# A change to a kernel

A Trainium2 kernel in Tile. Each change is traced through the code before it is run; then its result is given, and at the end why.

## The inputs

From the reference program:

~~~python
D_MODEL = 1024
BATCH = 1
SEQ = 1024
DEPTH = 2
GRID_W = 64
BLOCK_Q = 128
CHUNK = 128
ROPE_THETA = 10000.0
EPS = 1e-6
A_HEADS = 8
A_KV_HEADS = 2
A_HEAD_DIM = 64
A_WIDTH = A_HEADS * A_HEAD_DIM
A_KV_WIDTH = A_KV_HEADS * A_HEAD_DIM
B_GROUPS = 4
B_GROUP_DIM = 128
B_WIDTH = B_GROUPS * B_GROUP_DIM
M_HEADS = 4
M_HEAD_DIM = 128
M_WIDTH = M_HEADS * M_HEAD_DIM
MEM_LEN = 256
N_BRANCH = 3
BRANCH_WIDTH = 512
IN_SPLITS = (A_WIDTH, A_KV_WIDTH, A_KV_WIDTH, A_WIDTH,
             B_WIDTH, B_WIDTH, B_WIDTH,
             M_WIDTH, M_WIDTH,
             N_BRANCH * D_MODEL)
IN_WIDTH = sum(IN_SPLITS)
kernel_name = "hybrid_gqa_gmlp_memory_encoder"
_first_inputs = setup_inputs
_narrow_inputs = setup_inputs
~~~

The reference program's inputs, by name, type and shape:

~~~text
x: float32 [1, 1024, 1024]
mem: float32 [1, 256, 1024]
norm_g: float32 [2, 1024]
w_in: float32 [2, 1024, 6912]
q_norm_g: float32 [2, 64]
k_norm_g: float32 [2, 64]
sg_ln_g: float32 [2, 512]
sg_ln_b: float32 [2, 512]
w_s: float32 [2, 4, 128, 128]
b_s: float32 [2, 4, 128]
mem_norm_g: float32 [2, 1024]
w_mem_kv: float32 [2, 1024, 1024]
w_br: float32 [2, 3, 512, 1024]
w_out: float32 [2, 1024, 1024]
final_g: float32 [1024]
~~~

## The kernel

This version passes the check below.

~~~python
from contextlib import ExitStack
import concourse.bass as bass
import concourse.tile as tile
from concourse import mybir
from concourse.masks import make_identity
from concourse._compat import with_exitstack
F32 = mybir.dt.float32
F32R = mybir.dt.float32r
AF = mybir.ActivationFunctionType
ALU = mybir.AluOpType
AX = mybir.AxisListType
PSUM = bass.MemoryType.PSUM
P = 128
T = 1024
D = 1024
NT = T // P
KT = D // P
DEPTH = 2
EPS = 1e-6
GRID_W = 64
MEM = 256
NB = 3
IN_W = 6912
Q0, K0, V0, ZA0, UB0, VB0, ZB0, QM0, ZM0, G0 = 0, 512, 640, 768, 1280, 1792, 2304, 2816, 3328, 3840
MOVING = {1: "b11", 2: "b21", 3: "b22", 4: "t4", 5: "t1", 6: "t2", 7: "t3"}
PLACE = {1: -1, 6: 1, 2: 2, 7: 4, 5: 5, 4: 7, 3: 10}
EARLY = 4
AHEAD = 7
LEAD = 3
@with_exitstack
def trunk(ctx, tc, x_in, mem, norm_g, w_in, q_norm_g, k_norm_g, sg_ln_g, sg_ln_b, w_s, b_s,
          mem_norm_g, w_mem_kv, w_br, w_out, final_g, rope_t, out):
    nc = tc.nc
    const = ctx.enter_context(tc.tile_pool(name="const", bufs=1))
    slp = ctx.enter_context(tc.tile_pool(name="slp", bufs=15))
    wp = ctx.enter_context(tc.tile_pool(name="wp", bufs=8))
    rawp = ctx.enter_context(tc.tile_pool(name="rawp", bufs=2))
    b2p = ctx.enter_context(tc.tile_pool(name="b2p", bufs=18))
    sm = ctx.enter_context(tc.tile_pool(name="sm", bufs=4))
    dram = ctx.enter_context(tc.tile_pool(name="dram", bufs=1, space=bass.MemoryType.DRAM))
    ps_t = ctx.enter_context(tc.tile_pool(name="ps_t", bufs=2, space=PSUM))
    ps_m = ctx.enter_context(tc.tile_pool(name="ps_m", bufs=1, space=PSUM))
    def slab(shape=(P, 4, 512), dt=F32R):
        return slp.tile(list(shape), dt, name="s8", tag="s8")
    def wt(shape=(P, 4, 256), dt=F32R):
        return wp.tile(list(shape), dt, name="wt", tag="wt")
    def b2(dt=F32, shape=(P, 512)):
        return b2p.tile(list(shape), dt, name="b2", tag="b2")
    wide = [None]
    def psS(dt=F32):
        return wide[0].tile([P, 1024], dt, name="psS", tag="psS")
    def psB(dt=F32):
        return wide[0].tile([P, 512], dt, name="psB", tag="psB")
    scope = [ctx.enter_context(ExitStack())]
    def banks(n):
        scope[0].close()
        wide[0] = scope[0].enter_context(tc.tile_pool(name="ps%d" % n, bufs=n, space=PSUM, reuse_waits="tile"))
    def psT(dt=F32):
        return ps_t.tile([P, 512], dt, name="psT", tag="psT")
    def psM(dt=F32):
        return ps_m.tile([P, 512], dt, name="psM", tag="psM")
    def psA(dt=F32):
        return ps_m.tile([P, 512], dt, name="psA", tag="psA")
    def f32(ap):
        return ap.bitcast(F32)
    def pe(op):
        tc.stamp_issue_order_token(op.ins, "pe")
    def dma(out, in_):
        nc.sync.dma_start(out=out, in_=in_)
    eye = b2()[:, :P]
    make_identity(nc, eye)
    identr = const.tile([P, P], F32R, name="identr")
    nc.vector.tensor_copy(identr, eye)
    ident = f32(identr)
    mhalf = const.tile([P, 8], F32, name="mhalf")
    nc.vector.memset(mhalf, -0.5)
    def dt_(name, shape):
        return dram.tile(list(shape), F32, name=name)
    x_mid = dt_("x_mid", (T, D))
    def mm3(ps, sh, sl, mh, ml, start, stop, skip=False):
        pe(nc.tensor.matmul(ps, sh, mh, start=start, stop=False, skip_group_check=skip))
        pe(nc.tensor.matmul(ps, sh, ml, start=False, stop=False, skip_group_check=skip))
        pe(nc.tensor.matmul(ps, sl, mh, start=False, stop=stop, skip_group_check=skip))
    def turn(out, in_, idn=None):
        pe(nc.tensor.transpose(out, in_, ident if idn is None else idn))
    def split(h, l, src, scale=None, lo=None):
        lo = lo or nc.vector
        if scale is None:
            nc.scalar.copy(h, src)
            lo.tensor_tensor(out=l, in0=src, in1=f32(h), op=ALU.subtract)
        else:
            nc.scalar.activation(h, src, AF.Copy, scale=scale)
            return nc.vector.scalar_tensor_tensor(out=l, in0=src, scalar=scale, in1=f32(h),
                                                  op0=ALU.mult, op1=ALU.subtract)
    def rstd_of(ss, n, width):
        r = sm.tile([P, n], F32, name="rstd", tag="rstd%d" % n)
        with tc.high_priority(offset=300):
            nc.gpsimd.tensor_scalar(out=r, in0=ss, scalar1=1.0 / width, scalar2=EPS, op0=ALU.mult, op1=ALU.add)
            nc.gpsimd.tensor_tensor(out=r, in0=r, in1=mhalf[:, :n], op=ALU.pow)
        return r
    def rms_rows(x, gb, out=None):
        dump = wt((P, D), F32)
        ss = sm.tile([P, 1], F32, name="ss", tag="ss1")
        nc.scalar.activation(dump, x, AF.Square, accum_out=ss)
        r = rstd_of(ss, 1, D)
        nc.vector.scalar_tensor_tensor(out=x if out is None else out, in0=x, scalar=r, in1=gb, op0=ALU.mult, op1=ALU.mult)
    def fetch(src, c0, ncol, nk=KT, k0=0):
        raw = rawp.tile([P, nk, ncol], F32, name="raw", tag="raw")
        dma(raw, src[k0 * P:(k0 + nk) * P, c0:c0 + ncol].rearrange("(k p) n -> p k n", p=P))
        return raw
    def split_w(raw, lo=None):
        w = wt([P, 2] + [int(n) for n in raw.shape[1:]])
        tc.stamp_issue_order_token(nc.scalar.copy(w[:, 0], raw).ins, "cast")
        (lo or nc.gpsimd).tensor_tensor(out=w[:, 1], in0=raw, in1=f32(w[:, 0]), op=ALU.subtract)
        return w[:, 0], w[:, 1]
    kv_d = [dt_("kv_d%d" % l, (4, P, 4, MEM)) for l in range(DEPTH)]
    raw_kv = []
    wanted = [(l, n) for l in range(DEPTH) for n in range(4)]
    def get_kv():
        if wanted:
            l, n = wanted.pop(0)
            raw_kv.append(fetch(w_mem_kv[l], n * 256, 256))
    def memory(l):
        gb = wt((P, D), F32)
        rows = slab((P, 2, D), F32)
        dma(rows[:, 0], mem[0, :P])
        dma(gb, mem_norm_g[l].partition_broadcast(P))
        dma(rows[:, 1], mem[0, P:2 * P])
        yield
        for mt in range(2):
            rms_rows(rows[:, mt], gb)
        mTh, mTl = slab((P, KT, MEM)), slab((P, KT, MEM))
        for mt in range(2):
            for i in range(2):
                pt = psT()
                for j in range(4):
                    turn(pt[:, j * P:(j + 1) * P], rows[:, mt, (4 * i + j) * P:(4 * i + j + 1) * P])
                m = slice(mt * P, (mt + 1) * P)
                k = slice(4 * i, 4 * i + 4)
                split(mTh[:, k, m], mTl[:, k, m], pt.rearrange("p (k t) -> p k t", k=4))
        yield
        for n in range(4):
            raw = raw_kv.pop(0)
            get_kv()
            W = [split_w(raw[:, i:i + 2], nc.vector if i % 4 else nc.gpsimd) for i in range(0, KT, 2)]
            for j in range(2):
                ps = psB()[:, :256]
                c = slice(j * P, (j + 1) * P)
                for kt in range(KT):
                    wh, wl = W[kt // 2]
                    if n < 2:
                        mm3(ps, wh[:, kt % 2, c], wl[:, kt % 2, c], mTh[:, kt], mTl[:, kt], kt == 0, kt == KT - 1)
                    else:
                        mm3(ps, mTh[:, kt, c], mTl[:, kt, c], wh[:, kt % 2], wl[:, kt % 2], kt == 0, kt == KT - 1)
                s = b2(F32R, (P, 2, 256))
                split(s[:, 0], s[:, 1], ps)
                if n < 2:
                    dma(kv_d[l][2 * n + j, :, :2].rearrange("p a m -> p a m"), f32(s))
                else:
                    for h in range(2):
                        dma(kv_d[l][2 * (n - 2) + h, :, 2:, c], f32(s[:, :, h * P:(h + 1) * P]))
            yield
    class Tokens:
        def __init__(self):
            self.ops = {}
            self.later = []
        def get(self, name):
            if name not in self.ops:
                self.ops[name] = slab(), slab()
            return self.ops[name]
        def rest(self):
            return [z[2] for z in sorted(self.later, key=lambda z: (("t3", "t1", "t4").index(z[0]), z[1]))]
        def put(self, y, tt):
            c = slice((tt % 4) * P, (tt % 4 + 1) * P)
            pts = []
            for i in range(2):
                pt = (psM, psA)[i]() if tt % 2 else psT()
                for j in range(4):
                    turn(pt[:, j * P:(j + 1) * P], y[:, (4 * i + j) * P:(4 * i + j + 1) * P])
                pts.append(pt.rearrange("p (k t) -> p k t", k=4))
            if tt < 4:
                for i, name in enumerate(("b11", "b21")):
                    h, l = self.get(name)
                    split(h[:, :, c], l[:, :, c], pts[i])
                return
            four = (P, 4, P)
            tensor = nc.vector.tensor_tensor
            b12 = b2(F32, four)
            nc.scalar.copy(b12, pts[0])
            h, l = self.get("b22")
            split(h[:, :, c], l[:, :, c], pts[1])
            t1, t2, t3, t4 = (b2(F32, four) for _ in range(4))
            b11, b21 = (tuple(f32(z)[:, :, c] for z in self.get(n)) for n in ("b11", "b21"))
            tensor(out=t3, in0=pts[1], in1=b12, op=ALU.subtract)
            tensor(out=t1, in0=b12, in1=b11[0], op=ALU.subtract)
            tensor(out=t1, in0=t1, in1=b11[1], op=ALU.subtract)
            tensor(out=t2, in0=pts[1], in1=t1, op=ALU.subtract)
            h, l = self.get("t2")
            split(h[:, :, c], l[:, :, c], t2, lo=nc.gpsimd if tt < NT - 1 else nc.vector)
            tensor(out=t4, in0=b21[0], in1=t2, op=ALU.subtract)
            tensor(out=t4, in0=t4, in1=b21[1], op=ALU.add)
            def part(name, t):
                def step():
                    h, l = self.get(name)
                    split(h[:, :, c], l[:, :, c], t, lo=nc.gpsimd if tt % 2 else nc.vector)
                self.later.append((name, tt, step))
            for name, t in (("t3", t3), ("t1", t1), ("t4", t4)):
                part(name, t)
    def combos(quad):
        a11, a12, a21, a22 = (quad(j, k) for j in range(2) for k in range(2))
        tensor = nc.vector.tensor_tensor
        def part():
            return b2(F32, (P, 4, P))
        def rest():
            s1, s2 = part(), part()
            tensor(out=s1, in0=a21, in1=a22, op=ALU.add)
            tensor(out=s2, in0=s1, in1=a11, op=ALU.subtract)
            yield 6, split_w(s2)
            s3 = part()
            tensor(out=s3, in0=a11, in1=a21, op=ALU.subtract)
            yield 7, split_w(s3)
            s4 = part()
            tensor(out=s4, in0=a12, in1=s2, op=ALU.subtract)
            yield 5, split_w(s1)
            yield 4, split_w(a22)
            yield 3, split_w(s4)
        return a11, a12, rest()
    zbank = [0]
    class Block:
        def __init__(self, use):
            self.use = use
        def product(self, p, w, h):
            def mm(ps, start):
                for k in range(4):
                    mm3(ps, w[0][:, k], w[1][:, k], h[0][:, k], h[1][:, k], start and k == 0, k == 3, skip=True)
            def add(ps, t, o):
                with tc.high_priority(offset=400):
                    nc.vector.tensor_tensor(out=o, in0=ps, in1=t, op=ALU.add)
            if p == 1:
                self.X = psB()
                mm(self.X, True)
                self.c1 = b2()
                with tc.high_priority(offset=400):
                    nc.scalar.copy(self.c1, self.X)
            elif p == 6:
                self.Y = psB()
                mm(self.Y, True)
                self.u2 = b2()
                add(self.Y, self.c1, self.u2)
            elif p == 2:
                mm(self.X, False)
                self.use(0, 0, self.X, True)
            elif p == 7:
                mm(self.Y, False)
                self.u3 = b2()
                add(self.Y, self.c1, self.u3)
            elif p == 5:
                zbank[0] = 1 - zbank[0]
                self.Z = psM() if zbank[0] else psA()
                mm(self.Z, True)
                add(self.Z, self.u3, self.u3)
                self.use(1, 1, self.u3, False)
            elif p == 4:
                mm(self.Y, False)
                add(self.Y, self.c1, self.c1)
                self.use(1, 0, self.c1, False)
            else:
                mm(self.Z, False)
                add(self.Z, self.u2, self.u2)
                self.use(0, 1, self.u2, False)
    def half(th):
        return slice(th * 512, (th + 1) * 512)
    class Layer:
        def __init__(self, l):
            def d(name, *shape):
                return dt_(f"{name}{l}", shape)
            self.l = l
            self.proj = d("proj_d", 10, P, T)
            self.uz = d("uz_d", 4, P, T)
            self.za = d("za_d", 4, P, T)
            self.zm = d("zm_d", 4, P, T)
            self.qm = d("qm_d", 4, P, 2, T)
            self.g = d("g_d", 3 * KT, P, T)
            self.yb = d("yb_d", 4, P, 2, T)
            self.k = d("k_d", 2, P, 2, T)
            self.v = d("v_d", P, 2, NT, P)
            self.qs = d("qs_d", 2, NT, P, 512)
    def blocks(L):
        def silu2(z):
            t = b2()
            nc.scalar.activation(t, z, AF.Tanh, scale=0.5)
            nc.vector.scalar_tensor_tensor(out=t, in0=t, scalar=1.0, in1=z, op0=ALU.add, op1=ALU.mult)
            return t
        def keep(dst):
            def use(j, th, z, bank):
                if bank:
                    t = b2()
                    nc.scalar.copy(t, z)
                    z = t
                dma(dst[j][:, half(th)], z)
            return use
        def gate(dst):
            def use(j, th, z, bank):
                dma(dst[j][:, half(th)], silu2(z))
            return use
        def both(dst):
            got = {}
            def use(j, th, z, bank):
                got[j, th] = z
                if (0, th) in got and (1, th) in got:
                    a = silu2(got[1, th])
                    u = got[0, th]
                    (nc.gpsimd if th else nc.vector).tensor_tensor(out=a, in0=a, in1=u, op=ALU.mult)
                    dma(dst[:, half(th)], a)
            return use
        def parts(dst):
            def use(j, th, z, bank):
                h, lo = b2(F32R), b2(F32R)
                split(h, lo, z, lo=nc.vector if bank else nc.gpsimd)
                dma(dst[j][:, 0, half(th)], f32(h))
                dma(dst[j][:, 1, half(th)], f32(lo))
            return use
        def logit(dst):
            def use(j, th, z, bank):
                t = b2() if bank else z
                nc.scalar.activation(t, z, AF.Tanh, scale=0.5)
                dma(dst[j][:, half(th)], t)
            return use
        out = [(K0, V0, keep(L.proj[4:6]))]
        out += [(Q0 + i * 256, Q0 + i * 256 + P, keep(L.proj[2 * i:2 * i + 2])) for i in range(2)]
        out += [(UB0 + f * P, ZB0 + f * P, both(L.uz[f])) for f in range(4)]
        out += [(VB0 + i * 256, VB0 + i * 256 + P, keep(L.proj[6 + 2 * i:8 + 2 * i])) for i in range(2)]
        out += [(ZA0 + i * 256, ZA0 + i * 256 + P, gate(L.za[2 * i:2 * i + 2])) for i in range(2)]
        out += [(QM0 + i * 256, QM0 + i * 256 + P, parts(L.qm[2 * i:2 * i + 2])) for i in range(2)]
        out += [(ZM0 + i * 256, ZM0 + i * 256 + P, gate(L.zm[2 * i:2 * i + 2])) for i in range(2)]
        out += [(G0 + i * 256, G0 + i * 256 + P, logit(L.g[2 * i:2 * i + 2])) for i in range(12)]
        return out
    def in_proj(L, H, between, side, closing):
        todo = blocks(L)
        n = len(todo)
        seq = [(b + j, p) for b in range(0, EARLY, 2) for p in (1, 2) for j in range(2)]
        seq += [(b + j, p) for b in range(0, EARLY, 2) for p in (6, 7, 5, 4, 3) for j in range(2)]
        seq += sorted(((b, p) for b in range(EARLY, n) for p in PLACE), key=lambda z: 7 * z[0] + PLACE[z[1]])
        state = [Block(use) for _, _, use in todo]
        src = w_in[L.l]
        loads = [(todo[b][0], todo[b + 1][0]) for b in range(0, EARLY, 2)] + [z[:2] for z in todo]
        raws, rests, ops = [], {}, {}
        def get_raw():
            if loads:
                cols = loads.pop(0)
                raw = rawp.tile([P, KT, 2, P], F32, name="raw", tag="raw")
                if cols[1] == cols[0] + P:
                    dma(raw.rearrange("p k j n -> p k (j n)"), src[:, cols[0]:cols[0] + 2 * P].rearrange("(k p) n -> p k n", p=P))
                else:
                    for j, c in enumerate(cols):
                        dma(raw[:, :, j], src[:, c:c + P].rearrange("(k p) n -> p k n", p=P))
                raws.append(raw)
        def quad(raw):
            return lambda j, k: raw[:, 4 * k:4 * k + 4, j]
        def operand(b, p):
            if b < EARLY and p < 3:
                o = split_w(quad(raws[0])(b % 2, p - 1), nc.vector if p == 2 else nc.gpsimd)
                if b % 2 and p == 2:
                    raws.pop(0)
                    get_raw()
                return o
            if b not in rests:
                rests[b] = combos(quad(raws.pop(0)))
            if p < 3:
                return split_w(rests[b][p - 1])
            q, o = next(rests[b][2])
            assert q == p
            if p == 4:
                get_raw()
            return o
        get_raw()
        get_raw()
        made = 0
        running = []
        for i, (b, p) in enumerate(seq):
            while made < min(i + 1 + AHEAD, len(seq)):
                ops[seq[made]] = operand(*seq[made])
                made += 1
            state[b].product(p, ops.pop((b, p)), H.get(MOVING[p]))
            between(i)
            while side and side[0][0] <= i:
                running.append([i, side.pop(0)[1]])
            if i == len(seq) - 8:
                closing()
            for r in [r for r in running if r[0] <= i][:2]:
                m = next(r[1], None)
                if m is None:
                    running.remove(r)
                else:
                    r[0] = i + m
        assert not running and not side
    class Rope:
        def __init__(self, v, tab, nh, tt, out, sq):
            self.v, self.nh, self.out, self.sq = v, nh, out, sq
            self.cos, self.sin = tab[:, 0, tt], tab[:, 1, tt]
        def heads(self, t):
            return t.rearrange("p (h d) -> p h d", h=self.nh)
        def begin(self):
            nc.scalar.activation(self.sq, self.v, AF.Square)
            nc.vector.tensor_tensor(out=self.heads(self.out), in0=self.heads(self.v),
                                    in1=self.cos.unsqueeze(1).broadcast_to([P, self.nh, 64]), op=ALU.mult)
        def turn(self):
            nh = self.nh
            ss = sm.tile([P, nh], F32, name="ssq", tag="ssq%d" % nh)
            nc.vector.tensor_reduce(out=ss, in_=self.heads(self.sq), axis=AX.X, op=ALU.add)
            self.r = rstd_of(ss, nh, 64)
            v5 = self.v.rearrange("p (h a s f) -> p h a s f", h=nh, a=2, s=2)
            o5 = self.sq.rearrange("p (h a s f) -> p h a s f", h=nh, a=2, s=2)
            s5 = self.sin.rearrange("p (a s f) -> p a s f", a=2, s=2)
            for s in range(2):
                nc.vector.tensor_tensor(out=o5[:, :, :, s], in0=v5[:, :, :, 1 - s],
                                        in1=s5[:, :, s].unsqueeze(1).broadcast_to([P, nh, 2, 16]), op=ALU.mult)
            nc.vector.tensor_tensor(out=self.out, in0=self.out, in1=self.sq, op=ALU.add)
        def end(self):
            t3 = self.heads(self.out)
            nc.vector.tensor_tensor(out=t3, in0=t3, in1=self.r.unsqueeze(2).broadcast_to([P, self.nh, 64]), op=ALU.mult)
            return t3
    def rope_table(tab, gb, cs, scale):
        nc.vector.scalar_tensor_tensor(out=tab[:, 0], in0=cs[:, 0], scalar=scale, in1=gb.unsqueeze(1).broadcast_to([P, NT, 64]),
                                       op0=ALU.mult, op1=ALU.mult)
        g5 = gb.rearrange("p (a s f) -> p a s f", a=2, s=2)
        c5 = cs[:, 1].rearrange("p t (a s f) -> p t a s f", a=2, s=2)
        o5 = tab[:, 1].rearrange("p t (a s f) -> p t a s f", a=2, s=2)
        for a in range(2):
            for s in range(2):
                nc.vector.scalar_tensor_tensor(out=o5[:, :, a, s], in0=c5[:, :, a, s], scalar=scale,
                                               in1=g5[:, a, 1 - s].unsqueeze(1).broadcast_to([P, NT, 16]), op0=ALU.mult, op1=ALU.mult)
    tabs = [None]
    def tables(l):
        cs = wt((P, 2, NT, 64), F32)
        dma(cs, rope_t)
        t = b2()
        gains = [t[:, i * 64:(i + 1) * 64] for i in range(2)]
        dma(gains[0], k_norm_g[l].partition_broadcast(P))
        dma(gains[1], q_norm_g[l].partition_broadcast(P))
        yield 2
        tab = slab((P, 2, 2, NT, 64), F32)
        rope_table(tab[:, 0], gains[0], cs, 1.0)
        rope_table(tab[:, 1], gains[1], cs, 0.125)
        tabs[0] = tab[:, 0], tab[:, 1]
    def qkv(L, tt):
        t = slice(tt * P, (tt + 1) * P)
        qt, kt = b2(F32, (P, 4, P)), b2(F32, (P, 2, P))
        dma(qt, L.proj[0:4, :, t].rearrange("f p t -> p f t"))
        dma(kt, L.proj[4:6, :, t].rearrange("f p t -> p f t"))
        yield 4
        pt = psT()
        for f in range(2):
            turn(pt[:, f * P:(f + 1) * P], kt[:, f])
        kr = b2()
        nc.scalar.copy(kr[:, :256], pt[:, :256])
        pt = psT()
        for f in range(4):
            turn(pt[:, f * P:(f + 1) * P], qt[:, f])
        qr = b2()
        nc.scalar.copy(qr, pt)
        yield 1
        v = kr[:, P:2 * P].rearrange("p (g d) -> p g d", g=2)
        vs = b2(F32R, (P, 2, 2, 64))
        nc.scalar.copy(vs[:, :, 0], v)
        tabk, tabq = tabs[0]
        tmp = b2()
        k = Rope(kr[:, :P], tabk, 2, tt, tmp[:, :P], tmp[:, P:2 * P])
        q = Rope(qr, tabq, 8, tt, b2(), b2())
        k.begin()
        q.begin()
        yield 1
        nc.vector.tensor_tensor(out=vs[:, :, 1], in0=v, in1=f32(vs[:, :, 0]), op=ALU.subtract)
        dma(L.v[:, :, tt], f32(vs).rearrange("p g s d -> p g (s d)"))
        q.turn()
        k.turn()
        yield 1
        q, k = q.end(), k.end()
        yield 1
        ks = b2(F32R, (P, 2, 2, 2, 64))
        for s in range(2):
            nc.scalar.copy(ks[:, :, 0, s], k)
        qs = [b2(F32R, (P, 4, 2, 64)) for _ in range(2)]
        for g in range(2):
            nc.scalar.copy(qs[g][:, :, 0], q[:, 4 * g:4 * g + 4])
        yield 1
        for s in range(2):
            nc.vector.tensor_tensor(out=ks[:, :, 1, s], in0=k, in1=f32(ks[:, :, 0, s]), op=ALU.subtract)
        for g in range(2):
            nc.vector.tensor_tensor(out=qs[g][:, :, 1], in0=q[:, 4 * g:4 * g + 4], in1=f32(qs[g][:, :, 0]), op=ALU.subtract)
        yield 1
        pt = psT(F32R)
        for g in range(2):
            for i in range(2):
                turn(pt[:, (2 * g + i) * P:(2 * g + i + 1) * P], ks[:, g, i].rearrange("p s d -> p (s d)"), identr)
        o = b2(F32R)
        nc.scalar.copy(o, f32(pt))
        for g in range(2):
            dma(L.k[g, :, :, t], f32(o[:, g * 256:(g + 1) * 256]).rearrange("p (i t) -> p i t", i=2))
        yield 1
        for g in range(2):
            pt = psT(F32R)
            for h in range(4):
                turn(pt[:, h * P:(h + 1) * P], qs[g][:, h].rearrange("p s d -> p (s d)"), identr)
            o = b2(F32R)
            nc.scalar.copy(o, f32(pt))
            dma(L.qs[g, tt], f32(o))
    spat = [None]
    def spatial_consts(l):
        c = slab((P, 2048), F32)
        gbb = c[:, :1024].rearrange("p (i n) -> p i n", i=2)
        dma(gbb[:, 0], sg_ln_g[l].partition_broadcast(P))
        dma(gbb[:, 1], sg_ln_b[l].partition_broadcast(P))
        w = b2(F32, (P, 4, P))
        dma(w, w_s[l].rearrange("g p q -> p g q"))
        bs = b2(F32, (P, 4, P))
        dma(bs, b_s[l].partition_broadcast(P))
        yield 2
        pt = psT()
        for g in range(4):
            turn(pt[:, g * P:(g + 1) * P], w[:, g])
        wsT = wt((P, 4, 2, P))
        split(wsT[:, :, 0], wsT[:, :, 1], pt.rearrange("p (g q) -> p g q", g=4))
        spat[0] = gbb, wsT, bs
    def spatial(L, tt):
        t = slice(tt * P, (tt + 1) * P)
        vt, uz = b2(F32, (P, 4, P)), b2(F32, (P, 4, P))
        dma(vt, L.proj[6:10, :, t].rearrange("f p t -> p f t"))
        dma(uz, L.uz[:, :, t].rearrange("f p t -> p f t"))
        yield 4
        gbb, wsT, bs = spat[0]
        v = psT()
        for f in range(4):
            turn(v[:, f * P:(f + 1) * P], vt[:, f])
        st = sm.tile([P, 6], F32, name="st", tag="st")
        nc.vector.bn_stats(st, v)
        mv = sm.tile([P, 2], F32, name="mv", tag="mv")
        nc.vector.bn_aggr(mv, st)
        vn = b2()
        nc.vector.tensor_scalar(out=vn, in0=v, scalar1=mv[:, 0:1], scalar2=None, op0=ALU.subtract)
        r = rstd_of(mv[:, 1:2], 1, 1)
        yield 1
        nc.vector.scalar_tensor_tensor(out=vn, in0=vn, scalar=r, in1=gbb[:, 0], op0=ALU.mult, op1=ALU.mult)
        nc.vector.tensor_tensor(out=vn, in0=vn, in1=gbb[:, 1], op=ALU.add)
        yield 1
        vh, vl = b2(F32R), b2(F32R)
        nc.scalar.copy(vh, vn)
        yield 1
        nc.vector.tensor_tensor(out=vl, in0=vn, in1=f32(vh), op=ALU.subtract)
        yield 1
        m = b2(F32, (P, 4, P))
        for j in range(2):
            mx = psT()
            for g in range(2):
                c = slice((2 * j + g) * P, (2 * j + g + 1) * P)
                o = mx[:, g * 256:(g + 1) * 256]
                pe(nc.tensor.matmul(o, vh[:, c], wsT[:, 2 * j + g], start=True, stop=False))
                pe(nc.tensor.matmul(o[:, :P], vl[:, c], wsT[:, 2 * j + g, 0], start=False, stop=True))
            mx = mx.rearrange("p (g s q) -> p g s q", g=2, s=2)
            mj = m[:, 2 * j:2 * j + 2]
            nc.vector.tensor_tensor(out=mj, in0=mx[:, :, 1], in1=bs[:, 2 * j:2 * j + 2], op=ALU.add)
            nc.vector.tensor_tensor(out=mj, in0=mx[:, :, 0], in1=mj, op=ALU.add)
        nc.vector.tensor_tensor(out=m, in0=m, in1=uz, op=ALU.mult)
        yield 1
        y = b2(F32R, (P, 4, P)), b2(F32R, (P, 4, P))
        nc.scalar.activation(y[0], m, AF.Copy, scale=0.5)
        yield 1
        nc.vector.scalar_tensor_tensor(out=y[1], in0=m, scalar=0.5, in1=f32(y[0]), op0=ALU.mult, op1=ALU.subtract)
        for i in range(2):
            dma(L.yb[:, :, i, t].rearrange("f p t -> p f t"), f32(y[i]))
    def branch(L, n, y, merged, bank=psM, done=lambda d, th: None):
        first = n == 1
        closed = []
        raws = [fetch(w_br[L.l, n], 0, 512, 4)]
        W = {}
        def pieces(d0):
            if d0 < KT and d0 not in W:
                for j in range(2):
                    W[d0 + j] = split_w(raws[d0 // 4][:, :, (d0 % 4 + j) * P:(d0 % 4 + j + 1) * P])
        pieces(0)
        yield
        raws.append(fetch(w_br[L.l, n], 512, 512, 4))
        order = [(d0, th) for d0 in range(0, KT, 2) for th in range(2)]
        if not first:
            order.sort(key=lambda z: z[1])
        for d0, th in order:
            if th or not first:
                pieces(d0 + 2)
            for d in (d0, d0 + 1):
                wh, wl = W[d]
                t = b2()
                dma(t, L.g[n * KT + d][:, half(th)])
                up = bank()
                for kt in range(4):
                    mm3(up, wh[:, kt], wl[:, kt], y[th][0][:, kt], y[th][1][:, kt], kt == 0, kt == 3)
                    if kt < 3:
                        yield
                if first and len(merged) == d0 // 2:
                    merged.append(slab((P, 2, T), F32))
                m = merged[d0 // 2][:, d % 2, half(th)]
                o = m if first else t
                with tc.high_priority(offset=200):
                    op = nc.vector.scalar_tensor_tensor(out=o, in0=t, scalar=1.0, in1=up, op0=ALU.add, op1=ALU.mult)
                if n == 0:
                    tc.stamp_issue_order_token(op.ins, "merge")
                if not first:
                    nc.gpsimd.tensor_tensor(out=m, in0=m, in1=t, op=ALU.add)
                closed.append((d, th))
                if len(closed) > 2:
                    done(*closed.pop(0))
                yield
        for z in closed:
            done(*z)
    def cross(L, after):
        kv = []
        def heads(i):
            s = slab((P, 2, 4, MEM))
            dma(f32(s), kv_d[L.l][2 * i:2 * i + 2].rearrange("h p a m -> p h a m"))
            kv.extend((s[:, 0], s[:, 1]))
        sc = P ** -0.5
        units = [(h, th) for th in range(2) for h in range(4)]
        y = []
        ps = {}
        def load(h, th):
            q = b2(F32R), b2(F32R)
            for i in range(2):
                dma(f32(q[i]), L.qm[h][:, i, half(th)])
            return q
        def scores(i, qh, ql):
            h, th = units[i]
            S = psS()
            for i0 in range(2):
                pair = [(slice(j * P, (j + 1) * P), S[:, j * MEM:(j + 1) * MEM]) for j in (i0, i0 + 2)]
                for t, o in pair:
                    pe(nc.tensor.matmul(o, qh[:, t], kv[h][:, 0], start=True, stop=False))
                    pe(nc.tensor.matmul(o, qh[:, t], kv[h][:, 1], start=False, stop=False))
                for t, o in pair:
                    pe(nc.tensor.matmul(o, ql[:, t], kv[h][:, 0], start=False, stop=True))
            nm = sm.tile([P, 4], F32, name="nm4", tag="nm4")
            nc.vector.tensor_reduce(out=nm, in_=S.rearrange("p (i m) -> p i m", i=4), axis=AX.X, op=ALU.max, negate=True)
            nc.vector.tensor_scalar(out=nm, in0=nm, scalar1=sc, scalar2=None, op0=ALU.mult)
            p = ps[i] = wt((P, T), F32)
            sums = sm.tile([P, 4], F32, name="sums4", tag="sums4")
            for j in range(4):
                o = slice(j * MEM, (j + 1) * MEM)
                nc.scalar.activation(p[:, o], S[:, o], AF.Exp, bias=nm[:, j:j + 1], scale=sc, accum_out=sums[:, j:j + 1])
            nc.vector.reciprocal(sums, sums)
            for j in range(4):
                o = slice(j * MEM, (j + 1) * MEM)
                nc.gpsimd.tensor_scalar(out=p[:, o], in0=p[:, o], scalar1=sums[:, j:j + 1], scalar2=1.0, op0=ALU.mult, op1=ALU.mult)
        def turned(i):
            p = ps.pop(i)
            parts = []
            for mt in range(2):
                pt = psT()
                for j in range(4):
                    turn(pt[:, j * P:(j + 1) * P], p[:, j * MEM + mt * P:j * MEM + (mt + 1) * P])
                parts.append((b2(F32R), b2(F32R)))
                split(*parts[mt], pt)
            return parts
        def values(i, parts):
            h, th = units[i]
            z = b2()
            dma(z, L.zm[h][:, half(th)])
            acc = psA()
            for mt in range(2):
                m = slice(mt * P, (mt + 1) * P)
                mm3(acc, kv[h][:, 2, m], kv[h][:, 3, m], *parts[mt], mt == 0, mt == 1)
            if len(y) == th:
                y.append((slab(), slab()))
            nc.vector.tensor_tensor(out=z, in0=acc, in1=z, op=ALU.mult)
            split(y[th][0][:, h], y[th][1][:, h], z, 0.5)
        def more(n):
            for _ in range(n):
                next(fill, None)
        q = load(*units[0])
        heads(0)
        fill = yield
        heads(1)
        for i in range(len(units) + 1):
            if i < len(units):
                scores(i, *q)
                if i + 1 < len(units):
                    q = load(*units[i + 1])
            more(4)
            if i:
                parts = turned(i - 1)
                more(4)
                values(i - 1, parts)
            if i == len(units) - 1:
                after(y)
        for _ in fill:
            pass
        yield
    def attention(L, fill, after):
        kS = []
        V = None
        def keys(g):
            s = slab((P, 2, T))
            dma(f32(s), L.k[g])
            kS.append(s)
        keys(0)
        qSs = {}
        def query(g, tt):
            q = b2(F32R, (P, 4, P))
            dma(f32(q), L.qs[g, tt].rearrange("p (h t) -> p h t", h=4))
            qSs[g, tt] = q
        query(0, 0)
        V = slab((P, 2, NT, P))
        dma(f32(V), L.v)
        units = [(g, tt, pr) for g in range(2) for tt in range(NT) for pr in range(2)]
        n = len(units)
        pp, chunks, accs, o, y = {}, {}, {}, {}, {}
        def scores(k, hh):
            g, tt, pr = units[k]
            qS = qSs[g, tt]
            h = 2 * pr + hh
            S = psS()
            for b in range(2):
                s = half(b)
                pe(nc.tensor.matmul(S[:, s], qS[:, h], kS[g][:, 0, s], start=True, stop=False))
                pe(nc.tensor.matmul(S[:, s], qS[:, h], kS[g][:, 1, s], start=False, stop=True))
            nm = sm.tile([P, 1], F32, name="nm", tag="nm")
            nc.vector.tensor_reduce(out=nm, in_=S, axis=AX.X, op=ALU.max, negate=True)
            if hh == 0:
                pp[k] = slab((P, 2, T), F32)
            p = pp[k][:, hh]
            sums = sm.tile([P, 1], F32, name="sums", tag="sums")
            nc.scalar.activation(p, S, AF.Exp, bias=nm, accum_out=sums)
            nc.vector.reciprocal(sums, sums)
            nc.gpsimd.tensor_scalar(out=p, in0=p, scalar1=sums, scalar2=1.0, op0=ALU.mult, op1=ALU.mult)
        def turned(G):
            k, c = divmod(G, 4)
            pt = psT()
            for j in range(2):
                for h in range(2):
                    kt = 2 * c + j
                    turn(pt[:, (2 * j + h) * P:(2 * j + h + 1) * P], pp[k][:, h, kt * P:(kt + 1) * P])
            chunks[G] = b2(F32R), b2(F32R)
            with tc.high_priority(offset=100):
                split(*chunks[G], pt)
        def weigh(G):
            k, c = divmod(G, 4)
            g, tt, pr = units[k]
            if c == 0:
                accs[k] = psA()
            acc = accs[k]
            for i, pv in enumerate(chunks.pop(G)):
                for j in range(2):
                    pe(nc.tensor.matmul(acc[:, :256], V[:, g, 2 * c + j], pv[:, j * 256:(j + 1) * 256],
                                        start=c + i + j == 0, stop=c == 3 and i + j == 2))
            if c < 3:
                return
            if g not in o:
                o[g] = slab((P, 2, T), F32)
            b = b2()
            both, tmp = b[:, :256], b[:, 256:256 + P]
            nc.scalar.copy(both, acc[:, :256])
            t = slice(tt * P, (tt + 1) * P)
            ob = o[g][:, pr]
            nc.scalar.copy(tmp[:64], both[64:, :P])
            nc.scalar.copy(tmp[64:], both[:64, P:])
            nc.gpsimd.tensor_tensor(out=ob[:64, t], in0=both[:64, :P], in1=tmp[:64], op=ALU.add)
            nc.gpsimd.tensor_tensor(out=ob[64:, t], in0=both[64:, P:], in1=tmp[64:], op=ALU.add)
        def finish(f, th):
            s = half(th)
            sz = b2()
            dma(sz, L.za[f][:, s])
            if th not in y:
                y[th] = slab(), slab()
            of = o[f // 2][:, f % 2, s]
            nc.vector.tensor_tensor(out=of, in0=of, in1=sz, op=ALU.mult)
            split(y[th][0][:, f], y[th][1][:, f], of, 0.5)
        for i in range(1, 3):
            query(*units[2 * i][:2])
        yield
        todo = [(k, hh) for k in range(n) for hh in range(2)]
        for i in range(5):
            scores(*todo.pop(0))
            next(fill, None)
        for G in range(LEAD):
            turned(G)
        for G in range(4 * n):
            k, c = divmod(G, 4)
            weigh(G)
            if G + LEAD < 4 * n:
                turned(G + LEAD)
            if todo and c % 2 == 0:
                scores(*todo.pop(0))
            if k % 2 == 0 and c == 0 and k + 6 < n:
                query(*units[k + 6][:2])
            if G == 24:
                keys(1)
            if G == 4 * n - 12:
                after(y)
            if G in FINISH:
                finish(*FINISH[G])
            if G * 9 // 16 < (G + 1) * 9 // 16:
                next(fill, None)
        for _ in fill:
            pass
        for f, th in FINISH_LAST:
            finish(f, th)
    def out_proj(L, mT, x_src, half_done, done, after, resident):
        xt = {}
        def load(c):
            W = []
            for k0 in (0, 4):
                raw = fetch(w_out[L.l], c * 512, 512, 4, k0)
                W += [split_w(raw[:, i], nc.vector if i % 2 else nc.gpsimd) for i in range(4)]
            return W
        def rows(i):
            return slice(2 * i * P, (2 * i + 2) * P)
        def pair(i, cs=slice(0, D)):
            xt[i] = slab((P, 2, D), F32)
            dma(xt[i][:, :, cs], x_src[rows(i), cs].rearrange("(i p) d -> p i d", p=P))
        def products(op, tt, W, kts):
            t = slice((tt % 4) * P, (tt % 4 + 1) * P)
            for kt in kts:
                h, l = mT[tt // 4][kt // 4]
                wh, wl = W[kt]
                mm3(op, h[:, kt % 4, t], l[:, kt % 4, t], wh, wl, kt == 0, kt == KT - 1)
        def add(op, x):
            nc.vector.tensor_tensor(out=x, in0=op, in1=x, op=ALU.add)
        W = load(0)
        for th in range(2):
            if resident:
                pair(2 * th)
                pair(2 * th + 1)
            xs = []
            for i in range(4):
                tt = 4 * th + i
                if resident:
                    xs.append(xt[tt // 2][:, tt % 2, :512])
                else:
                    xs.append(b2())
                    dma(xs[i], x_src[tt * P:(tt + 1) * P, :512])
            ops = [psM(), psA(), psB(), psB()] if th else [psB() for _ in range(4)]
            steps = [(kt, i) for kt in range(KT) for i in range(4)]
            if th:
                steps.sort(key=lambda z: z[1])
            for kt, i in steps:
                products(ops[i], 4 * th + i, W, [kt])
                if kt == KT - 1:
                    tt = 4 * th + i
                    add(ops[i], xs[i])
                    half_done(tt, xs[i])
                    if not resident:
                        dma(x_mid[tt * P:(tt + 1) * P, :512], xs[i])
        W = load(1)
        for tt in range(NT):
            if not resident and tt % 2 == 0:
                pair(tt // 2, slice(512, D))
                dma(xt[tt // 2][:, :, :512], x_mid[rows(tt // 2), :512].rearrange("(i p) d -> p i d", p=P))
            op = psB()
            products(op, tt, W, range(KT))
            x = xt[tt // 2][:, tt % 2]
            add(op, x[:, 512:])
            done(tt, x)
            after(tt)
    banks(4)
    H = Tokens()
    gb = wt((P, D), F32)
    x0 = {}
    def take_x(i):
        s = slab((P, 2, D), F32)
        dma(s, x_in[0, 2 * i * P:(2 * i + 2) * P].rearrange("(i p) d -> p i d", p=P))
        x0[2 * i], x0[2 * i + 1] = s[:, 0], s[:, 1]
    def norm_x(tt):
        rms_rows(x0[tt], gb)
    def second_half(H, put):
        done = []
        def between(i):
            if i in (0, 2):
                put(NT - 2 + i // 2)
            for step in [z for z in H.rest() if z not in done][:2 if i else 0]:
                done.append(step)
                step()
        return between
    def put_x(tt):
        H.put(x0.pop(tt), tt)
    mems = [memory(0), memory(1)]
    next(mems[0])
    get_kv()
    take_x(0)
    dma(gb, norm_g[0].partition_broadcast(P))
    get_kv()
    take_x(1)
    next(mems[0])
    next(mems[0])
    next(mems[1])
    norm_x(0)
    next(mems[0])
    put_x(0)
    norm_x(1)
    take_x(2)
    next(mems[0])
    put_x(1)
    norm_x(2)
    take_x(3)
    next(mems[1])
    next(mems[0])
    put_x(2)
    norm_x(3)
    next(mems[1])
    put_x(3)
    norm_x(4)
    norm_x(5)
    next(mems[1])
    norm_x(6)
    next(mems[1])
    put_x(4)
    norm_x(7)
    next(mems[1])
    put_x(5)
    between = second_half(H, put_x)
    for l in range(DEPTH):
        L = Layer(l)
        side = [(4, tables(l))]
        side += [(27 + 9 * tt, qkv(L, tt)) for tt in range(NT)]
        side += [(95, spatial_consts(l))]
        side += [(103 + 9 * tt, spatial(L, tt)) for tt in range(NT)]
        xatt = cross(L, lambda y: start_m(y))
        in_proj(L, H, between, side, lambda: next(xatt))
        merged = []
        banks(2)
        yb = []
        for th in range(2):
            s = slab(), slab()
            for i in range(2):
                dma(f32(s[i]), L.yb[:, :, i, half(th)].rearrange("f p t -> p f t"))
            yb.append(s)
        later = []
        def start(*g):
            later.extend(g)
            for x in g:
                next(x)
        b_fill = branch(L, 1, yb, merged)
        next(b_fill)
        def start_m(y):
            m = branch(L, 2, y, merged)
            start(m, attention(L, m, lambda y: start(branch(L, 0, y, merged, psB, turned))))
        mT = [[None, None], [None, None]]
        def turned(d, th):
            if mT[th][d // 4] is None:
                mT[th][d // 4] = slab(), slab()
            h, l = mT[th][d // 4]
            tc.stamp_issue_order_token(split(h[:, d % 4], l[:, d % 4], merged[d // 2][:, d % 2, half(th)], 0.5).ins, "merge")
        xatt.send(b_fill)
        for _ in later.pop():
            pass
        banks(4)
        for _ in later.pop():
            pass
        part = []
        def square(x, name, bufs=None):
            ss = sm.tile([P, 1], F32, name=name, tag=name, bufs=bufs or 4)
            nc.scalar.activation(b2(), x, AF.Square, accum_out=ss)
            return ss
        def first_half(tt, x):
            ss = square(x, "ssp", NT)
            nc.gpsimd.tensor_scalar(out=ss, in0=ss, scalar1=1.0 / D, scalar2=EPS, op0=ALU.mult, op1=ALU.add)
            part.append(ss)
        def rstd(tt, x):
            r = sm.tile([P, 1], F32, name="rstd", tag="rstd1")
            ss = square(x[:, 512:], "ss1")
            with tc.high_priority(offset=300):
                nc.gpsimd.tensor_scalar(out=r, in0=ss, scalar1=1.0 / D, scalar2=part[tt], op0=ALU.mult, op1=ALU.add)
                nc.gpsimd.tensor_tensor(out=r, in0=r, in1=mhalf[:, :1], op=ALU.pow)
            return r
        gb = slab((P, D), F32)
        if l + 1 < DEPTH:
            dma(gb, norm_g[l + 1].partition_broadcast(P))
            H = Tokens()
            rows = {}
            def done(tt, x):
                dma(x_mid[tt * P:(tt + 1) * P, 512:], x[:, 512:])
                r = rstd(tt, x)
                nc.vector.scalar_tensor_tensor(out=x, in0=x, scalar=r, in1=gb, op0=ALU.mult, op1=ALU.mult)
                rows[tt] = x
            def after(tt):
                if tt > 1:
                    H.put(rows.pop(tt - 2), tt - 2)
            out_proj(L, mT, x_in[0], first_half, done, after, False)
            between = second_half(H, lambda tt: H.put(rows.pop(tt), tt))
        else:
            dma(gb, final_g.partition_broadcast(P))
            def half_done(tt, x):
                first_half(tt, x)
                nc.gpsimd.tensor_tensor(out=x, in0=x, in1=gb[:, :512], op=ALU.mult)
            def done(tt, x):
                r = rstd(tt, x)
                nc.scalar.activation(x[:, :512], x[:, :512], AF.Copy, scale=r)
                nc.vector.scalar_tensor_tensor(out=x[:, 512:], in0=x[:, 512:], scalar=r, in1=gb[:, 512:], op0=ALU.mult, op1=ALU.mult)
                for c in range(2):
                    cs = slice(c * 512, (c + 1) * 512)
                    dma(out[0, tt * P:(tt + 1) * P, cs], x[:, cs])
            out_proj(L, mT, x_mid, half_done, done, lambda tt: None, True)
FINISH = {110: (0, 0), 112: (1, 0), 115: (0, 1), 118: (1, 1), 121: (2, 0), 124: (3, 0)}
FINISH_LAST = ((2, 1), (3, 1))
_INS = ['x', 'mem', 'norm_g', 'w_in', 'q_norm_g', 'k_norm_g', 'sg_ln_g', 'sg_ln_b', 'w_s', 'b_s',
        'mem_norm_g', 'w_mem_kv', 'w_br', 'w_out', 'final_g']
def _rope_tables():
    import numpy as np
    t = np.arange(T)
    inv = (np.float32(10000.0) ** (-np.arange(16, dtype=np.float32) / np.float32(16))).astype(np.float32)
    ang = np.stack([(t // GRID_W).astype(np.float32)[:, None] * inv, (t % GRID_W).astype(np.float32)[:, None] * inv], 1)
    c, s = np.cos(ang), np.sin(ang)
    cos = np.stack([c, c], 2).reshape(T, 64).astype(np.float32)
    sin = np.stack([-s, s], 2).reshape(T, 64).astype(np.float32)
    return np.ascontiguousarray(np.stack([cos, sin]).reshape(2, NT, P, 64).transpose(2, 0, 1, 3))
def kernel(**inputs):
    import numpy as _np
    import concourse.bacc as _bacc
    import concourse.tile as _tile
    from concourse import mybir as _mybir
    from concourse.bass_utils import run_bass_kernel_spmd as _run
    nc = _bacc.Bacc("TRN2", target_bir_lowering=False, num_devices=1)
    arrays, args = {}, []
    given = {n: _np.ascontiguousarray(inputs[n]) for n in _INS}
    given["rope"] = _rope_tables()
    for name, a in given.items():
        arrays[f"in_{name}_dram"] = a
        args.append(nc.dram_tensor(f"in_{name}_dram", a.shape, _mybir.dt.from_np(a.dtype), kind="ExternalInput").ap())
    args.append(nc.dram_tensor("out_0_dram", (1, T, D), F32, kind="ExternalOutput").ap())
    with _tile.TileContext(nc) as tc:
        trunk(tc, *args)
    r = _run(nc, [arrays], core_ids=[0])
    return r.results[0]["out_0_dram"]
~~~

## The check

Each version is built for the chip and then run in the instruction-level simulator with its race detector on. The run must end, and the outputs must be finite and agree with the reference within bounds. A version can fail by a data race, a semaphore race, a deadlock, NaN or inf, wrong values, a read of memory that it has not written, or a refusal by the build. The simulator fills memory that was never written with NaN and refuses most reads of bytes that still belong to an earlier tile. Tile gives a tile its slot at its first write; tiles of one tag take their slots in the order in which the code first writes them, while other ready work may be reordered; a deadlock over slots is found when the kernel is built. The race detector takes semaphore waits and drains, with what follows from them, as order. Queue order serves between TensorE's matmuls and transposes, except in the row-tile case below; on another engine it does not order a compute instruction's write after an earlier compute instruction's read, whatever the distance. It also counts as data races, when nothing orders them, two engines on one PSUM bank and 32-partition quadrant, reads included; two matmuls from different row tiles of one tiling mode into one bank and quadrant; and two Pool instructions in which different Q7 cores both read or both write the same 16 partitions, the cores being counted from each operand's start partition. A wait on an engine's compute instruction covers its earlier compute instructions. Most reads of SBUF or PSUM bytes last written under another tensor's name are refused, padding included.

## Change 1, to the kernel above

~~~diff
--- before.py
+++ after.py
@@ -24,7 +24,7 @@
 Q0, K0, V0, ZA0, UB0, VB0, ZB0, QM0, ZM0, G0 = 0, 512, 640, 768, 1280, 1792, 2304, 2816, 3328, 3840
 MOVING = {1: "b11", 2: "b21", 3: "b22", 4: "t4", 5: "t1", 6: "t2", 7: "t3"}
 PLACE = {1: -1, 6: 1, 2: 2, 7: 4, 5: 5, 4: 7, 3: 10}
-EARLY = 4
+EARLY = 6
 AHEAD = 7
 LEAD = 3
 @with_exitstack
@@ -196,13 +196,13 @@
             tensor(out=t1, in0=t1, in1=b11[1], op=ALU.subtract)
             tensor(out=t2, in0=pts[1], in1=t1, op=ALU.subtract)
             h, l = self.get("t2")
-            split(h[:, :, c], l[:, :, c], t2, lo=nc.gpsimd if tt < NT - 1 else nc.vector)
+            split(h[:, :, c], l[:, :, c], t2, lo=nc.vector)
             tensor(out=t4, in0=b21[0], in1=t2, op=ALU.subtract)
             tensor(out=t4, in0=t4, in1=b21[1], op=ALU.add)
             def part(name, t):
                 def step():
                     h, l = self.get(name)
-                    split(h[:, :, c], l[:, :, c], t, lo=nc.gpsimd if tt % 2 else nc.vector)
+                    split(h[:, :, c], l[:, :, c], t, lo=nc.gpsimd if name == "t4" else nc.vector)
                 self.later.append((name, tt, step))
             for name, t in (("t3", t3), ("t1", t1), ("t4", t4)):
                 part(name, t)
@@ -873,7 +873,7 @@
         def between(i):
             if i in (0, 2):
                 put(NT - 2 + i // 2)
-            for step in [z for z in H.rest() if z not in done][:2 if i else 0]:
+            for step in [z for z in H.rest() if z not in done][:1 if i > 2 else 0]:
                 done.append(step)
                 step()
         return between
~~~

### Trace

1. The diff, hunk by hunk.
- `EARLY = 6`: alters `seq`, `loads` and `operand` in `in_proj`. It touches the psB, psM/psA, wt, raw and b2 tags.
- The low part of `t2` moves to VectorE for every `tt`.
- The low parts of t3/t1 go to VectorE and those of t4 to Pool.
- `between` runs one delayed step per product from i = 3, where it ran two from i = 1.

2. The new `seq`. The first comprehension gives 12 entries: (0,1),(1,1),(0,2),(1,2) at i=0..3, blocks 2 and 3 at 4..7, blocks 4 and 5 at 8..11. The second gives pair 0/1 at 12..21, pair 2/3 at 22..31, pair 4/5 at 32..41. Within 12..21: (0,6),(1,6),(0,7),(1,7),(0,5),(1,5),(0,4),(1,4),(0,3),(1,3). From block 6 on, the `PLACE` order applies.

3. Raw loads. `loads` becomes pairs (0,1),(2,3),(4,5), then every block. Two are fetched first, and each early pair's last p=2 operand pops one and fetches one. After three pairs `raws` holds blocks 0 and 1, which `combos` pops at (0,6) and (1,6). Later fetches come at p=4. The FIFO matches the blocks, so the loads are sound.

4. Moving operands against the delayed steps. `put` of tiles 6 and 7 comes after i=0 and i=2, so all 12 steps exist by i=3. At one a trip, t3 finishes after i=6, t1 after 10, t4 after 14. First uses are t2 at i=12, t3 at 14, t1 at 16, t4 at 18. Each is complete in program order before its use.

5. Engine legality of the moved subtractions. `t`, `t2` and the slabs are SBUF tiles, so both VectorE and Pool may use them. The remaining `lo=nc.gpsimd` touches no PSUM.

6. PSUM slots of psB. `banks(4)` makes a pool with `n` = 4, and `psB` is its only tag used here, so four slots. `self.X = psB()` at p=1; at p=2 `self.use(0, 0, self.X, True)`. How long does X live? For `keep`, `if bank:` copies it into b2 and the slot is freed. Blocks 0, 1 and 2 (K0 and the two Q0 entries) use `keep`.

7. Blocks 3..6 use `both`, which only does `got[j, th] = z`; for bank X nothing is copied. X is read at `in1=u` once `(1, 0)` has arrived, and that comes from p=4: `self.use(1, 0, self.c1, False)`. So X of a `both` block holds a psB slot from p=1 to that block's p=4.

8. Count with the old value 4: only block 3 is early and `both`. X3 plus Y0 and Y1 makes three slots, then X3 plus Y2 and Y3 makes three. It fits.

9. Count with 6: X0, X1, X2 come and go; X3, X4, X5 remain after i=11, using three slots. At i=12 (0,6) writes `self.Y = psB()`, the fourth. At i=13 (1,6) writes Y1, needing a fifth. Who can free one? Y0 goes after (0,4) at i=18; X3 after (3,4) at i=29; X4 and X5 after i=38 and 39. All need matmuls later than (1,6).

10. Could TensorE pass (1,6) and run (0,7),(0,5),(0,4) first? Every matmul is stamped by `tc.stamp_issue_order_token(op.ins, "pe")`, an issue-order token in code order. The token's body is not printed; its name and its use on each `pe` call indicate a fixed order. With it, (1,6) waits on a slot freed only behind it. The earlier psB users, the `memory` generators, are exhausted before `in_proj`, so they add and free nothing. The cycle stands.

11. Remaining place: `side` still has `(27 + 9 * tt, qkv(L, tt))`. At i=27 the product is (3,5), and qkv(0) reads `L.proj[0:4, :, t]`. Block 2 writes proj[3], half 0, at (2,4), which is i=28. With the old value (2,4) was at i=24. So the load is traced before the write of those DRAM bytes: a read of unwritten memory, if the kernel were built.

12. Weighing. Two faults follow from `EARLY = 6` alone. The slot cycle (X3, X4, X5, Y0 against Y1) is met while the kernel is being built; the early qkv load would show only in the simulator. The Pool and VectorE moves and the slower `between` look sound. The forecast is a deadlock over psB slots, with the unwritten `proj` read as the second candidate.

Verdict before the run: it deadlocks (chance of passing: 2 in 100).

### Result

The version deadlocked.

~~~text
DeadlockException: Deadlock detected!
Tile s8_3609 (needed by I-3610, InstDMACopy from kernel.py::69) is waiting for a slot of tag 's8' (without tag= or offset=, a tile's tag is its name) of pool 'slp' (bufs=15); all of that tag's slots are held by s8_1125, s8_1126, s8_1204, s8_1232, s8_1233, s8_1316, s8_1317, s8_321, s8_322, s8_325, s8_326, s8_837, s8_838, s8_849, s8_850.
Tile psB_1346 (needed by I-1347, InstMatmult from kernel.py::81) is waiting for a slot of tag 'psB' (without tag= or offset=, a tile's tag is its name) of pool 'ps4' (bufs=4); all of that tag's slots are held by psB_1163, psB_1241, psB_1263, psB_1326.
Tile wt_1363 (needed by I-1364, InstTensorCopy from kernel.py::113) is waiting for a slot of tag 'wt' (without tag= or offset=, a tile's tag is its name) of pool 'wp' (bufs=8); all of that tag's slots are held by wt_1184, wt_1217, wt_1238, wt_1260, wt_1282, wt_1299, wt_1320, wt_1343.
Tile raw_1505 (needed by I-1506, InstDMACopy from kernel.py::69) is waiting for a slot of tag 'raw' (without tag= or offset=, a tile's tag is its name) of pool 'rawp' (bufs=2); all of that tag's slots are held by raw_1302, raw_1323.
If the tiles on a line above must be live at the same time, raise bufs= for their tag or give some of them another tag.
  line 1026, in kernel: with _tile.TileContext(nc) as tc:
~~~

## Trying a fix

Step 9 found it: psB_1346 is Y1, and the four holders psB_1163, psB_1241, psB_1263, psB_1326 match X3, X4, X5, Y0. `both` must release its bank by copying X, as `keep` does. Step 11's early read needs qkv to start at 28.

~~~diff
--- before.py
+++ after.py
@@ -307,4 +307,8 @@
             got = {}
             def use(j, th, z, bank):
+                if bank:
+                    t = b2()
+                    nc.scalar.copy(t, z)
+                    z = t
                 got[j, th] = z
                 if (0, th) in got and (1, th) in got:
@@ -918,5 +922,5 @@
         L = Layer(l)
         side = [(4, tables(l))]
-        side += [(27 + 9 * tt, qkv(L, tt)) for tt in range(NT)]
+        side += [(28 + 9 * tt, qkv(L, tt)) for tt in range(NT)]
         side += [(95, spatial_consts(l))]
         side += [(103 + 9 * tt, spatial(L, tt)) for tt in range(NT)]
~~~

X3, X4 and X5 now leave psB right after p=2, so Y0 and Y1 find slots. At i=28 `side` runs after product (2,4), so all proj halves for qkv(0) are written. The risk is b2 with 18 slots: the copies bring about 17 live tiles near i=16, and the count near i=6 relies on delayed t steps running ahead, which need no b2 slot. The last qkv ends at 102, before spatial at 103. Chance of passing: 85 in 100.

The patched version passed the check.

The run confirms that the two hunks together pass; the patched version was not run on a chip. The patch cures the slot cycle and keeps `EARLY = 6`. It gives up the direct PSUM read in `both`, adding a ScalarE copy and a b2 tile per block, and starts each qkv one product later. That second hunk was not tested alone. Copying only in the early `both` blocks may be another place to mend; it was not run.

## Why change 1 failed

The deciding rule comes from the code and the build's message: a psB slot must become free without work queued behind its waiter in the "pe" order. `EARLY = 4` protected these lines, since it made only one `both` block, block 3, an early one that retains X while Y0 and Y1 are live.

Step 11's rule is that a DRAM load must be traced after the write of its bytes. With `EARLY = 4`, (2,4) came at product 24, ahead of the load at 27.

On a chip. The build stops while the instructions are being ordered, so no program exists and nothing reaches a chip.

The trace in hindsight. Steps 7 to 9 decided it, by the right cause. Step 2's count of 12 early entries holds, and so do step 9's releases after products 18, 29, 38 and 39.

Step 10 rested on the unprinted body of the issue-order token; the reported matmul wait for a psB slot agrees with its reading.

Step 11's second fault was never shown by a run, because the build stopped first. The order that it recounts holds in the code, and the patched version removes it by starting qkv(0) at product 28, the product that writes the last half it loads. Step 12's view that the engine moves and the slower `between` are sound is borne out, since the patched version keeps them and passes.

To carry over. When a change issues more first products before the products that release their PSUM tiles, count per consumer which tiles are copied out at once and which are kept, and compare the peak with the pool's slots under the fixed matmul order. Then check that every load placed by a product number still follows the writes of its bytes.
